# Seven-product (Strassen-Winograd) multiplication for four up-projection pairs, with the residual parked in DRAM and the SBUF pools and PSUM ring rearranged to make room

A Trainium2 kernel in Tile, reviewed for correctness before it was run.

## The reference

~~~python
import jax, jax.numpy as jnp
from jax import lax
import numpy as np
D_MODEL = 1024
BATCH = 1
SEQ = 512
DEPTH = 1
CHUNK = 64
CONV_WIDTH = D_MODEL // 2
CONV_GROUPS = 8
CONV_K = 3
ATTN_HEADS = 8
HEAD_DIM = 64
ATTN_WIDTH = ATTN_HEADS * HEAD_DIM
N_BRANCH = 2
Q_BLOCK = 128
FFN_HIDDEN = 2816
FFN_CONV_K = 3
EPS = 1e-6
IN_SPLITS = (CONV_WIDTH, CONV_WIDTH, CONV_WIDTH, ATTN_WIDTH, ATTN_WIDTH, ATTN_WIDTH, ATTN_HEADS, N_BRANCH * D_MODEL)
IN_WIDTH = sum(IN_SPLITS)
kernel_name = "hybrid_gated_conv_fox_convffn"
def rms_norm(x, g):
    x32 = x.astype(jnp.float32)
    y = x32 * lax.rsqrt(jnp.mean(x32 * x32, axis=-1, keepdims=True) + EPS)
    return y.astype(x.dtype) * g
def causal_dwconv(x, w):
    K = w.shape[0]
    S = x.shape[1]
    xp = jnp.pad(x, ((0, 0), (K - 1, 0), (0, 0)))
    y = xp[:, K - 1:K - 1 + S, :] * w[K - 1]
    for k in range(K - 1):
        y = y + xp[:, k:k + S, :] * w[k]
    return y
def forgetting_attention(q, k, v, log_f):
    B, S, H, hd = q.shape
    scale = 1.0 / np.sqrt(hd).astype(np.float32)
    F = jnp.cumsum(log_f, axis=1).transpose(0, 2, 1)
    qh = q.transpose(0, 2, 1, 3).astype(jnp.float32) * scale
    kh = k.transpose(0, 2, 1, 3).astype(jnp.float32)
    vh = v.transpose(0, 2, 1, 3).astype(jnp.float32)
    nb = S // Q_BLOCK
    q_blocks = qh.reshape(B, H, nb, Q_BLOCK, hd).transpose(2, 0, 1, 3, 4)
    fq_blocks = F.reshape(B, H, nb, Q_BLOCK).transpose(2, 0, 1, 3)
    k_pos = jnp.arange(S)
    def one_block(args):
        q_blk, fq_blk, i = args
        q_pos = i * Q_BLOCK + jnp.arange(Q_BLOCK)
        s = jnp.einsum('bhqd,bhkd->bhqk', q_blk, kh) + fq_blk[..., None] - F[:, :, None, :]
        s = jnp.where(k_pos[None, :] <= q_pos[:, None], s, -jnp.inf)
        p = jax.nn.softmax(s, axis=-1)
        return jnp.einsum('bhqk,bhkd->bhqd', p, vh)
    o = lax.map(one_block, (q_blocks, fq_blocks, jnp.arange(nb)))
    o = o.transpose(1, 0, 3, 2, 4).reshape(B, S, H * hd)
    return o.astype(q.dtype)
def setup_inputs(seed: int = 0) -> dict:
    key = jax.random.key(seed)
    ks = jax.random.split(key, 16)
    f32 = jnp.float32
    L = DEPTH
    x = jax.random.normal(ks[0], (BATCH, SEQ, D_MODEL), f32)
    norm_mix_g = 1.0 + 0.02 * jax.random.normal(ks[1], (L, D_MODEL), f32)
    w_in = jax.random.normal(ks[2], (L, D_MODEL, IN_WIDTH), f32) * D_MODEL ** -0.5
    b_f = 2.0 + 0.5 * jax.random.normal(ks[3], (L, ATTN_HEADS), f32)
    b_gate = 0.02 * jax.random.normal(ks[4], (L, N_BRANCH * D_MODEL), f32)
    conv_mix_w = jax.random.normal(ks[5], (L, CONV_K, CONV_WIDTH), f32) * CONV_K ** -0.5
    w_out_conv = jax.random.normal(ks[6], (L, CONV_WIDTH, D_MODEL), f32) * CONV_WIDTH ** -0.5
    w_out_attn = jax.random.normal(ks[7], (L, ATTN_WIDTH, D_MODEL), f32) * ATTN_WIDTH ** -0.5
    w_o = jax.random.normal(ks[8], (L, D_MODEL, D_MODEL), f32) * D_MODEL ** -0.5
    norm_ffn_g = 1.0 + 0.02 * jax.random.normal(ks[9], (L, D_MODEL), f32)
    w_up = jax.random.normal(ks[10], (L, D_MODEL, 2 * FFN_HIDDEN), f32) * D_MODEL ** -0.5
    conv_ffn_w = jax.random.normal(ks[11], (L, FFN_CONV_K, 2 * FFN_HIDDEN), f32) * FFN_CONV_K ** -0.5
    w_down = jax.random.normal(ks[12], (L, FFN_HIDDEN, D_MODEL), f32) * FFN_HIDDEN ** -0.5
    norm_f_g = 1.0 + 0.02 * jax.random.normal(ks[13], (D_MODEL,), f32)
    return {"x": x, "norm_mix_g": norm_mix_g, "w_in": w_in, "b_f": b_f, "b_gate": b_gate,
            "conv_mix_w": conv_mix_w, "w_out_conv": w_out_conv, "w_out_attn": w_out_attn,
            "w_o": w_o, "norm_ffn_g": norm_ffn_g, "w_up": w_up, "conv_ffn_w": conv_ffn_w,
            "w_down": w_down, "norm_f_g": norm_f_g}
def reference(x, norm_mix_g, w_in, b_f, b_gate, conv_mix_w, w_out_conv, w_out_attn,
              w_o, norm_ffn_g, w_up, conv_ffn_w, w_down, norm_f_g):
    B, S, _ = x.shape
    split_idx = list(np.cumsum(IN_SPLITS)[:-1])
    for l in range(DEPTH):
        h = rms_norm(x, norm_mix_g[l])
        proj = h @ w_in[l]
        cb, cc, cin, q, k, v, f_logit, g_logit = jnp.split(proj, split_idx, axis=-1)
        u = causal_dwconv(cc * cin, conv_mix_w[l])
        y_conv = (cb * u) @ w_out_conv[l]
        log_f = jax.nn.log_sigmoid((f_logit + b_f[l]).astype(jnp.float32))
        o = forgetting_attention(q.reshape(B, S, ATTN_HEADS, HEAD_DIM),
                                 k.reshape(B, S, ATTN_HEADS, HEAD_DIM),
                                 v.reshape(B, S, ATTN_HEADS, HEAD_DIM), log_f)
        y_attn = o @ w_out_attn[l]
        gates = jax.nn.sigmoid(g_logit + b_gate[l])
        g_conv, g_attn = jnp.split(gates, 2, axis=-1)
        x = x + (g_conv * y_conv + g_attn * y_attn) @ w_o[l]
        h = rms_norm(x, norm_ffn_g[l])
        up = causal_dwconv(h @ w_up[l], conv_ffn_w[l])
        a, b = jnp.split(up, 2, axis=-1)
        x = x + (jax.nn.silu(a) * b) @ w_down[l]
    return rms_norm(x, norm_f_g)
_drawn_inputs = setup_inputs
def setup_inputs(seed=0):
    import zlib
    import numpy as np
    out = dict(_drawn_inputs(seed))
    spreads = {}
    factors = {'norm_mix_g': 2.673, 'b_gate': 8.0, 'norm_ffn_g': 11.562, 'norm_f_g': 7.506}
    for name, (base, spread) in spreads.items():
        noise = np.random.default_rng([zlib.crc32(name.encode()), seed]).standard_normal(out[name].shape)
        drawn = base * np.exp(spread * noise) if base else spread * noise
        out[name] = __import__('jax').numpy.asarray(drawn.astype(out[name].dtype))
    for name, factor in factors.items():
        out[name] = (out[name] * factor).astype(out[name].dtype)
    return out
~~~

## The kernel before

This version passed the check below.

Parts that the change does not touch are left out, as marked.

~~~python
from contextlib import ExitStack
import concourse.bass as bass
import concourse.tile as tile
from concourse import mybir
from concourse.masks import make_identity
from concourse._compat import with_exitstack
F32 = mybir.dt.float32
F32R = mybir.dt.float32r
AF = mybir.ActivationFunctionType
ALU = mybir.AluOpType
P = 128
D = 1024
S = 512
KB = D // P
NT = S // P
H = 8
HD = 64
CW = 512
FFN = 2816
NP = FFN // P
EPS = 1e-6
AHEAD = 4
LOOK = 7
NRAW = AHEAD + 1
NWARM = 7
NPP = 4
NCT = 5
BIG = 1e30
PADL, PADR = 16, 120
G1, G2, GF, BG, CM, CF, BF = 0, 8, 16, 24, 40, 52, 184
ME, MO = 185, 186
NV = 187
VW = 4 * HD + H
PADW = {"h": 32, "l": 16}
PHASES = ((0, 12), (12, NP))
NG = 42
NF = 7
STEPS = (
    tuple(((i, q), (i, q + 1)) for i, q in ((0, 0), (0, 2), (1, 0), (1, 2), (0, 4), (1, 4)))
    + tuple(((i, q), (i, q + 1)) for i in (3, 2) for q in (0, 2, 4)),
    (
        ((2, 6), (2, 7)), ((2, 8), (2, 9)), ((0, 6), (0, 7)), ((2, 10), (0, 8)), ((0, 9), (0, 10)),
        ((1, 6), (1, 7)), ((1, 8), (1, 9)), ((1, 10),),
    ),
)
HELD = 2
GS = 2
NFF = len(STEPS[0]) + len(STEPS[1])
PLAIN = [(m, k) for m in (6, 7) for k in range(*PHASES[1])]
PCUTS = (0, 4, 12, 20)
@with_exitstack
def block_kernel(ctx, tc, xT, vecs, wv, win, wmix, wo, wup, wst, wdp, outT):
    nc = tc.nc
    PSUM = bass.MemoryType.PSUM
    cp = ctx.enter_context(tc.tile_pool(name="cp", bufs=1))
    wp = ctx.enter_context(tc.tile_pool(name="wp", bufs=2))
    ps = ctx.enter_context(tc.tile_pool(name="ps", bufs=1, space=PSUM))
    def keep(ins):
        return tc.keep_in_program_order(ins)
    def bank(i, name):
        return ps.tile([P, S], F32, tag=f"b{i}", name=name)
    def ring(*ids):
        st = [0]
        def f(name):
            st[0] += 1
            return bank(ids[(st[0] - 1) % len(ids)], name)
        return f
    vec = cp.tile([P, NV], F32, tag="vec", name="vec")
    def col(i):
        return vec[:, i : i + 1]
    ident = cp.tile([P, P], F32, tag="ident", name="ident")
    make_identity(nc, ident)
    ones = cp.tile([P, P], F32, tag="ones", name="ones")
    nc.vector.memset(ones, 1.0)
    tbl = cp.tile([4 * H, 1], F32, tag="tbl", name="tbl")
    nc.scalar.activation(tbl, ones[: 4 * H, :1], AF.Exp)
    warm = bank(7, "warm")
    for i in range(NWARM):
        keep(nc.tensor.matmul(warm[:, :P], ones, ones, start=True, stop=True))
    def wi(i):
        return (f"in{i}", win[i], D)
    conv_i = [[4 + i, 8 + i, i] for i in range(4)]
    qk_i = [[12 + i, 16 + i] for i in range(4)]
    early = qk_i[0] + qk_i[1]
    late = conv_i[0] + qk_i[2] + conv_i[1] + qk_i[3] + conv_i[2] + conv_i[3] + [20, 28]
    dsp = ctx.enter_context(tc.tile_pool(name="dsp", bufs=1, space=bass.MemoryType.DRAM))
    sums = {}
    groups = [[NFF + 2 * j, NFF + 2 * j + 1] for j in range(KB - GS)]
    ngate = len(groups)
    groups += [list(range(n, min(n + 2, NFF - 1))) for n in range(0, NFF - 1, 2)] + [[NFF - 1]]
    nstep = [len(d) for d in STEPS[0] + STEPS[1]] + [2] * (2 * (KB - GS))
    todo = []
    def group(i):
        ns = groups[i]
        t = dsp.tile([P, len(ns), D], F32, tag=f"sum{i}", name=f"sum{i}")
        for k, n in enumerate(ns):
            sums[n] = t[:, k, :]
        w = wst[ns[0] : ns[-1] + 1].rearrange("n p c -> p n c")
        h = nstep[ns[0]]
        w, f = ((lambda a, b, z=z: z[:, :, a * h * P // 2 : b * h * P // 2]) for z in (w, t))
        def copy(dst, src):
            return lambda: keep(nc.sync.dma_start(dst, src))
        def add(dst, src):
            return lambda: keep(nc.gpsimd.dma_start(dst, src, accum_op=ALU.add))
        return [
            copy(f(0, 4), w(6, 10)),
            add(f(0, 4), w(0, 4)),
            copy(f(4, 6), f(0, 2)),
            add(f(4, 6), w(2, 4)),
            copy(f(6, 8), f(4, 6)),
            add(f(6, 8), w(4, 6)),
        ]
    for i0, i1 in ((0, ngate), (ngate, len(groups))):
        for i in range(i0, i1, 3):
            todo += [op for ops in zip(*(group(x) for x in range(i, min(i + 3, i1)))) for op in ops]
    def tick():
        if todo:
            todo.pop(0)()
    def double(n):
        h = nstep[n]
        return [(f"P{n}", wst[n, :, : 3 * h * P], 3 * h * P), (f"F{n}", sums[n][:, : 4 * h * P], 4 * h * P)]
    def gate_n(j):
        return [NFF + 2 * (j - GS) + d for d in range(2)]
    stream = [(f"v{kb}", wv[kb], S + H) for kb in range(KB)]
    stream += [wi(i) for i in early + late]
    for j in range(KB):
        if 0 < j < GS:
            stream += [wi(20 + j), wi(28 + j)]
        elif j:
            for n in gate_n(j):
                stream += double(n)
        stream.append((f"mix{j}", wmix[j], D))
    stream += [(f"wo{j}", wo[j], D) for j in range(KB)]
    n = 0
    for ph, (j0, j1) in enumerate(PHASES):
        stream += [(f"up{j}", wup[j], D) for j in range(2 * j0, 2 * j1)]
        for _ in STEPS[ph]:
            stream += double(n)
            n += 1
    for c, (a, b) in enumerate(zip(PCUTS, PCUTS[1:])):
        stream.append((f"dp{c}", wdp[:, a * P : b * P], (b - a) * P))
    gs0 = [nm for nm, *_ in stream].index("mix0")
    raws, parts, order = [], [], {}
    later = []
    held = [0]
    def after_split():
        st = ExitStack()
        for ins in order.values():
            st.enter_context(tc.issue_after(ins))
        return st
    def load(upto):
        for k in range(len(raws), min(upto, len(stream) - 1) + 1):
            nm, src, ncol = stream[k]
            if held[0] == NRAW:
                return
            held[0] += 1
            raw = wp.tile([P, D], F32, tag="raw", name=f"raw_{nm}", bufs=NRAW)
# ... lines 158 to 160 left out
            else:
                keep(nc.sync.dma_start(raw[:, :ncol], src))
            raws.append(raw[:, :ncol])
    def run_later(k, us):
        n = 0
        while n < len(later):
            if later[n][0] <= k and later[n][1] <= us + 0.1:
                us -= later[n][1]
                with after_split():
                    later.pop(n)[3]()
            elif later[n][0] <= k:
                return
            else:
                n += 1
    def flush(banks=None):
        while any(banks is None or set(w[2]) & set(banks) for w in later):
            with after_split():
                later.pop(0)[3]()
    def split(hl=None):
        k = len(parts)
        if k == len(stream):
            return
        nm, _, ncol = stream[k]
        load(k + (LOOK if k >= gs0 else AHEAD))
        if k >= gs0 and (nm[0] in "imwu" or nm[0] == "F" and int(nm[1:]) % 2):
            tick()
        if hl is None:
            hl = []
            for x in "hl":
                if k == 0:
                    wp.tile([P, PADW[x]], F32, tag=f"pad{x}", name=f"pad_{x}")
                hl.append(wp.tile([P, D], F32R, tag=f"w{x}", name=f"w{x}_{nm}", bufs=2)[:, :ncol])
        hi, lo = hl
        raw = raws[k]
        if k == 0:
            for cs in (slice(0, VW), slice(VW, S + H)):
                keep(nc.vector.tensor_copy(hi[:, cs], raw[:, cs]))
        else:
            ins = nc.scalar.activation(hi, raw, AF.Copy)
            order["hi"] = ins.ins
            if k < KB:
                keep(ins)
        ins = nc.vector.tensor_sub(lo, raw, hi.bitcast(F32))
        order["lo"] = ins.ins
        if k < KB:
            keep(ins)
        held[0] -= 1
        parts.append((hi, lo))
        run_later(k, {"u": 1.7, "P": 1.6, "F": 0.75, "d": 0}.get(nm[0], 3.5))
    def chunk(name, hl=None):
        k = chunk.n
        chunk.n += 1
        assert stream[k][0] == name
        if len(parts) == k:
            split(hl)
        return parts[k]
    chunk.n = 0
    halves = [slice(0, S // 2), slice(S // 2, S)]
    def mm3(out, wh, wl, xh, xl, start, stop):
        n = out.shape[-1]
        cut = [slice(a, a + 2 * P) for a in range(0, n, 2 * P)] if n > 2 * P else [slice(0, n)]
        trio = ((wh, xh), (wl, xh), (wh, xl))
        for i, (w, x) in enumerate(trio):
            for c, cs in enumerate(cut):
                keep(nc.tensor.matmul(
                    out[:, cs], w, x[:, cs],
                    start=start and i == 0 and c == 0,
                    stop=stop and i == 2 and c == len(cut) - 1,
                ))
    def passes(prods, lead):
        todo = []
        for a, b in ((0, lead), (lead, len(prods))):
            if a == 0:
                todo += [(p, x) for p in prods[a:b] for x in (0, 2)] + [(p, 1) for p in prods[a:b]]
# ... lines 235 to 237 left out
        for (out, bk, wh, wl, xh, xl, opens, closes), x in todo:
            left.remove(bk)
            keep(nc.tensor.matmul(
                out, wl if x == 1 else wh, xl if x == 2 else xh,
                start=opens and bk not in seen, stop=closes and bk not in left,
            ))
            seen.add(bk)
    ex = cp.tile([P, NT], F32, tag="ex", name="ex")
    nc.gpsimd.memset(ex, -0.5)
    PROD = (
        (1, 0, 2, 0), (2, 1, 0, 0), (6, 2, 0, 1), (0, 6, 1, 0), (3, 3, 1, 1), (5, 4, 2, 1), (4, 5, 3, 0),
    )
    def place_of(f, s_, h=2):
        c = h * (f % 3 if f < 6 else 3) + s_
        return slice(c * P, (c + 1) * P)
    def pair(ns, form, banks):
        for d, n in enumerate(ns):
            for kind in "PF":
                wh, wl = chunk(f"{kind}{n}")
                out = []
                for s_ in range(2):
                    for f, g, b, h in PROD:
                        if (f < 3) == (kind == "P"):
                            cs = place_of(f, s_)
                            out.append((
                                banks[b][:, halves[h]], b, wh[:, cs], wl[:, cs], *form(2 * d + s_, g),
                                d == 0 and (kind == "P" or b == 3), d == 1 and kind == "F",
                            ))
                passes(out, len(out))
                if len(parts) == chunk.n:
                    split()
    def rstd_col(sums, n, bc, name):
        pc = bank(bc, f"pc_{name}")
        for i, sq in enumerate(sums):
            for t in range(n):
                keep(nc.tensor.matmul(
                    pc[:, t : t + 1], sq[:, t * P : (t + 1) * P], ones[:, 0:1],
                    start=i == 0 and t == 0, stop=i == len(sums) - 1 and t == n - 1,
                ))
        ms = cp.tile([P, NT], F32, tag="ms", name=f"ms_{name}", bufs=2)
        nc.vector.tensor_scalar(ms[:, :n], pc[:, :n], 1.0 / D, EPS, op0=ALU.mult, op1=ALU.add)
        rc = cp.tile([P, NT], F32, tag="rc", name=f"rc_{name}", bufs=2)
        nc.gpsimd.tensor_tensor(rc[:, :n], ms[:, :n], ex[:, :n], op=ALU.pow)
        return rc
    def rstd_bc(rc, n, bb, name):
        pb = bank(bb, f"pb_{name}")
        for t in range(n):
            keep(nc.tensor.matmul(
                pb[:, t * P : (t + 1) * P], rc[:, t : t + 1].to_broadcast([P, P]), ident,
                start=True, stop=True,
            ))
        return pb
    def rstd_sb(pb, name):
        rb = cp.tile([P, S], F32, tag="rb", name=f"rb_{name}")
        nc.scalar.activation(rb, pb, AF.Copy)
        return rb
    ab = ExitStack()
    abp = ab.enter_context(tc.tile_pool(name="abp", bufs=1))
    abp.tile([P, PADL], F32, tag="pad", name="pad_ab")
    xgh = abp.tile([P, KB, S], F32R, tag="xgh", name="xgh")
    xgl = abp.tile([P, KB, S], F32R, tag="xgl", name="xgl")
    oth = abp.tile([P, 4, S], F32R, tag="oth", name="oth")
    otl = abp.tile([P, 4, S], F32R, tag="otl", name="otl")
    ych = abp.tile([P, 4, S], F32R, tag="ych", name="ych")
    ycl = abp.tile([P, 4, S], F32R, tag="ycl", name="ycl")
    xqs = {}
    def x_load(q):
        xqs[q] = abp.tile([P, 2, S], F32, tag="xq", name=f"xq{q}", bufs=2)
        nc.gpsimd.dma_start(xqs[q], xT[:, 2 * q : 2 * q + 2, :])
    def x_sums(q):
        x = xqs[q]
        for i in range(2):
            nc.scalar.activation(x[:, i, :], x[:, i, :], AF.Copy, scale=col(G1 + 2 * q + i))
        (t1, t3), (t4, t2) = (b11, b12), (b21, b22) = [[x[:, i, h] for h in halves] for i in range(2)]
        nc.vector.tensor_sub(t1, b11, b12)
        nc.vector.tensor_sub(t3, b22, b12)
        nc.vector.scalar_tensor_tensor(t2, t1, -1.0, b22, op0=ALU.mult, op1=ALU.subtract)
        nc.vector.scalar_tensor_tensor(t4, t2, -1.0, b21, op0=ALU.mult, op1=ALU.subtract)
    at = ExitStack()
    ap = at.enter_context(tc.tile_pool(name="ap", bufs=1, side="right"))
    def ct(name):
        return ap.tile([P, S], F32, tag="ct", name=name, bufs=NCT)
    strip = ap.tile([P, S], F32, tag="strip", name="strip")
    nc.gpsimd.memset(strip, 0.0)
    nc.gpsimd.affine_select(
        out=strip[:, 3 * P :],
        in_=strip[:, 3 * P :],
# ... lines 325 to 330 left out
    vv = ap.tile([P, NT, 4, 2, P], F32R, tag="vv", name="vv")
# ... lines 332 to 336 left out
    def load_x(kb, cs=slice(0, S)):
        if kb == len(xs):
            if kb % 2 == 0:
                load_x.t = ap.tile([P, 2, S], F32, tag="qt" if kb < 4 else "ka", name=f"xs{kb}", bufs=2)
            xs.append(load_x.t[:, kb % 2, :])
        keep(nc.sync.dma_start(xs[kb][:, cs], xT[:, kb, cs]))
    x0 = ap.tile([P, S], F32, tag="pp", name="x0", bufs=NPP)[:, : S // 2 + KB]
    keep(nc.sync.dma_start(x0, vecs[:, NV:]))
    load(0)
    load_x(0, halves[1])
    for kb in range(1, AHEAD + 1):
        load_x(kb)
        load(kb)
    def x_of(kb, cs):
        return x0[:, : S // 2] if kb == 0 and cs.start == 0 and cs.stop == S // 2 else xs[kb][:, cs]
    def g1(kb):
        return x0[:, S // 2 + kb : S // 2 + kb + 1]
    def square_x(kb):
        if kb == 0:
            for h in halves:
                keep(nc.scalar.activation(ssq[:, h], x_of(0, h), AF.Square))
            return
        sq = ap.tile([P, S], F32, tag="pp", name=f"sq{kb}", bufs=NPP)
# ... lines 360 to 362 left out
    for kb in range(KB):
        cuts = halves if kb == 0 else [slice(0, S)]
        def x_hi():
            for cs in cuts:
                keep(nc.scalar.activation(xgh[:, kb, cs], x_of(kb, cs), AF.Copy, scale=g1(kb)))
        if kb == 1:
            x_hi()
        wh, wl = chunk(f"v{kb}")
        if AHEAD + kb < KB - 1:
            load_x(AHEAD + kb + 1)
        elif AHEAD + kb == KB - 1:
            keep(nc.sync.dma_start(vec, vecs[:, :NV]))
        if kb != 1:
            x_hi()
        for cs in cuts:
            keep(nc.vector.scalar_tensor_tensor(
                xgl[:, kb, cs], x_of(kb, cs), g1(kb), xgh.bitcast(F32)[:, kb, cs],
                op0=ALU.mult, op1=ALU.subtract,
            ))
        for i in squares[kb]:
            square_x(i)
        def vmm(t, x, w, start, stop, parts=(0, 1)):
            xt = x[:, kb, t * P : (t + 1) * P]
            if 0 in parts:
                keep(nc.tensor.matmul(pa[t][:, :VW], xt, w[:, :VW], start=start, stop=stop))
            if 1 in parts:
                keep(nc.tensor.matmul(
                    pb[t], xt, w[:, VW:], start=start and t % 2 == 0, stop=stop and t % 2 == 1
                ))
        trio = ((xgh, wh), (xgh, wl), (xgl, wh))
        if kb == 0:
            for i, (x, w) in enumerate(trio):
# ... lines 395 to 424 left out
    QB = [ap.tile([P, 2, S], F32R, tag=f"qb{i}", name=f"qb{i}") for i in range(2)]
    KBt = [ap.tile([P, 2, S], F32R, tag=f"kb{i}", name=f"kb{i}") for i in range(2)]
    AUX = (HD, 0)
# ... lines 428 to 432 left out
    QT, KA = {}, {}
    def put_f(dst, f0, eng):
        eng.dma_start(dst.bitcast(F32), fr[f0 : f0 + H + 1 : H, :].bitcast(F32))
    def evac_qk(pr, isq):
        def f(p):
# ... lines 438 to 443 left out
            a = ap.tile([P, 2, S], F32R, tag="qt" if isq else "ka", name=f"a_{nm}", bufs=2)
# ... lines 445 to 488 left out
    PT, PA = {}, {}
    KR = (HD + 4, P)
    def scores(pr, e, qb):
# ... lines 492 to 499 left out
        m = ap.tile([P, 4], F32, tag="m", name=f"m{pr}{e}{qb}", bufs=6)
# ... lines 501 to 503 left out
        pt = ap.tile([P, S], F32, tag="pp", name=f"pp{pr}{e}{qb}", bufs=NPP)
# ... lines 505 to 510 left out
    def transp(pr, e, qb):
        n = (qb + 1) * P
        half, r = qb // 2, qb % 2
        if r == 0:
            PT[pr, e, half] = [
                ap.tile([P, 2 * half + 2, 2 * P], F32R, tag=f"pt{x}{half}", name=f"pt{x}{pr}{e}{half}", bufs=2)
# ... lines 517 to 528 left out
    def attend(pr, half):
# ... lines 530 to 542 left out
        w = ap.tile([P, 2 * P], F32, tag="os", name=f"os{pr}{half}")
# ... lines 544 to 555 left out
    fr = ap.tile([4 * H, S], F32R, tag="fr", name="fr")
    zn = ap.tile([P, S], F32, tag="pp", name="zn", bufs=NPP)[:, : NT * 4 * H]
# ... lines 558 to 563 left out
    z, e, o = (ap.tile([n, S], F32, tag="pp", name=nm, bufs=NPP) for nm in ("fz", "fe", "fo"))
# ... lines 565 to 573 left out
    def forget_rows():
        hi = ap.tile([n, S], F32R, tag="ct", name="fh", bufs=NCT)
# ... lines 576 to 618 left out
    for idx in late:
# ... lines 620 to 622 left out
        else:
            ev = (evac_cb(i), evac_cc(i), evac_cin(i), evac_qk(i, True), evac_qk(i, False))[kind]
        fill += proj(idx, f"in{idx}", ev, acc)
    units = [(pr, e, qb) for pr in range(4) for hf in range(2) for qb in (2 * hf, 2 * hf + 1) for e in range(2)]
    LT, LA = 3, 5
    n = len(units)
    for i in range(n + LA):
        if i < n:
            scores(*units[i])
            tick()
        if i in (2, 6):
            x_load(i // 6)
        take = 1 if i < n + LA - 1 else len(fill)
        for _ in range(min(take, len(fill))):
            fill.pop(0)()
        if 0 <= i - LT < n:
            transp(*units[i - LT])
        if 0 <= i - LA < n:
            pr, e, qb = units[i - LA]
            if e == 1 and qb % 2 == 1:
                attend(pr, qb // 2)
        if i in (18, 26):
            with after_split():
                x_sums(i // 26)
    at.close()
    acc = ring(3, 4, 5, 6, 0, 1, 2, 7)
    gx = ExitStack()
    gxp = gx.enter_context(tc.tile_pool(name="gxp", bufs=1, side="right"))
    txh = gxp.tile([P, KB // 2, 4, 2 * P], F32R, tag="txh", name="txh")
    txl = gxp.tile([P, KB // 2, 4, 2 * P], F32R, tag="txl", name="txl")
    gxp.tile([P, PADR], F32, tag="pad", name="pad_gx")
    mg = ExitStack()
    mp = mg.enter_context(tc.tile_pool(name="mp", bufs=1))
    mh = mp.tile([P, KB, S], F32R, tag="mh", name="mh")
    ml = mp.tile([P, KB, S], F32R, tag="ml", name="ml")
    def mt(name):
        return mp.tile([P, S], F32, tag="mt", name=name, bufs=5)
    def x_parts(q):
        t = xqs.pop(q).rearrange("p a (h c) -> p (a h) c", h=2)
        nc.scalar.activation(txh[:, q], t, AF.Copy)
        nc.vector.tensor_sub(txl[:, q], t, txh.bitcast(F32)[:, q])
    def x_form(q, g):
        if g < 3:
            m, h = ((0, 0), (1, 0), (1, 1))[g]
            return xgh[:, 2 * q + m, halves[h]], xgl[:, 2 * q + m, halves[h]]
        i = (0, 3, 1, 2)[g - 3]
        return txh[:, q, i, :], txl[:, q, i, :]
    def evac_gate(idx, dst):
        def f(p):
            g = mt(f"g{idx}")
            nc.vector.tensor_mul(g, p, rb1)
            nc.scalar.activation(g, g, AF.Sigmoid, bias=col(BG + idx))
            dst.append(g)
        return f
    def gate_pair(j):
        p23, p45, p16, p7 = banks = [acc(f"gs{j}{i}") for i in range(4)]
        pair(gate_n(j), x_form, banks)
        while len(parts) < chunk.n + 2:
            split()
        a, z, b = mt(f"ga{j}"), mt(f"gz{j}"), mt(f"gb{j}")
        lo, hi = halves
        with after_split():
            nc.scalar.activation(z[:, lo], p16[:, lo], AF.Copy)
            nc.vector.tensor_add(z[:, hi], p16[:, hi], z[:, lo])
            nc.vector.tensor_add(a, p23, z)
            nc.vector.tensor_add(a[:, hi], p45[:, hi], a[:, hi])
            nc.vector.tensor_add(z[:, lo], p7[:, lo], z[:, hi])
            nc.vector.tensor_add(
                b.rearrange("p (h c) -> p h c", h=2), p45.rearrange("p (h c) -> p h c", h=2),
                z[:, lo].unsqueeze(1).to_broadcast([P, 2, 2 * P]),
            )
            nc.vector.tensor_mul(a, a, rb1)
# ... lines 695 to 702 left out
    for j in range(KB):
        gs = []
        if j == 0:
            evac_gate(0, gs)(gp[0])
            evac_gate(8, gs)(gp[1])
            with after_split():
                for q in range(2):
                    x_parts(q)
                    x_load(q + 2)
        elif j < GS:
            for c, ev in enumerate((evac_gate(j, gs), evac_gate(8 + j, gs))):
                run_all(proj(20 + 8 * c + j, f"g{c}{j}", ev, acc))
                with after_split():
                    x_sums(2 + c)
                    x_parts(2 + c)
        else:
            gs += gate_pair(j)
        wh, wl = chunk(f"mix{j}")
        yc, ya = acc(f"yc{j}"), acc(f"ya{j}")
        passes([
            (yc[:, cs], 0, wh[:, k * P : (k + 1) * P], wl[:, k * P : (k + 1) * P], ych[:, k, cs], ycl[:, k, cs],
             True, True)
            for k in range(4) for cs in halves
        ], 8)
        for k in range(4):
            ks = slice((4 + k) * P, (5 + k) * P)
            mm3(ya, wh[:, ks], wl[:, ks], oth[:, k, :], otl[:, k, :], k == 0, k == 3)
        if j >= GS:
            gate_act(j, *gs)
        a, b = gs
        nc.vector.tensor_mul(a, a, yc)
        nc.vector.tensor_mul(b, b, ya)
        nc.vector.tensor_add(a, a, b)
        nc.scalar.activation(mh[:, j, :], a, AF.Copy)
        nc.vector.tensor_sub(ml[:, j, :], a, mh.bitcast(F32)[:, j, :])
    gx.close()
    xp = ctx.enter_context(tc.tile_pool(name="xp", bufs=1, side="right"))
    x1 = xp.tile([P, KB, S], F32, tag="x1", name="x1")
    x1h = xp.tile([P, KB, S], F32R, tag="x1h", name="x1h")
    x1l = xp.tile([P, KB * S + PADR], F32R, tag="x1l", name="x1l")[:, : KB * S]
    x1l = x1l.rearrange("p (a b) -> p a b", b=S)
    ssq2 = xp.tile([P, S], F32, tag="ssq", name="ssq2")
    def square_into(ssq, x, first, pool, name):
        if first:
            nc.scalar.activation(ssq, x, AF.Square)
        else:
            sq = pool.tile([P, S], F32, tag="sq", name=name)
            nc.scalar.activation(sq, x, AF.Square)
            nc.gpsimd.tensor_add(ssq, ssq, sq)
    def lead(names, xh, xl, mid=None, late=None):
        w = [chunk(n) for n in names]
        p = [acc(f"p_{n}") for n in names]
        def part(i, kbs):
            for kb in kbs:
                ks = slice(kb * P, (kb + 1) * P)
                mm3(p[i], w[i][0][:, ks], w[i][1][:, ks], xh[:, kb, :], xl[:, kb, :], kb == 0, kb == KB - 1)
        part(0, range(KB - 1))
        if mid is not None:
            mid()
        part(1, range(4))
        part(0, (KB - 1,))
        part(1, range(4, KB))
        if late is not None:
            late()
        return p
    def block(name, xh, xl, lead=False):
        wh, wl = chunk(name)
        q = acc(f"p_{name}")
        for kb in range(KB):
            ks = slice(kb * P, (kb + 1) * P)
            if lead and kb < 2:
                if kb:
                    passes([
                        (q[:, cs], 0, wh[:, b], wl[:, b], xh[:, a, cs], xl[:, a, cs], True, False)
                        for a, b in enumerate((slice(0, P), ks)) for cs in halves
                    ], 4)
                continue
            mm3(q, wh[:, ks], wl[:, ks], xh[:, kb, :], xl[:, kb, :], kb == 0, kb == KB - 1)
        return q
    po = None
    for j in range(KB):
        if j == 0:
            po = lead(["wo0", "wo1"], mh, ml)
        p = po[j] if j < 2 else block(f"wo{j}", mh, ml)
        xr = mt(f"xr{j}")
        nc.gpsimd.dma_start(xr, xT[:, j, :])
        nc.vector.tensor_add(x1[:, j, :], p, xr)
        nc.scalar.activation(x1h[:, j, :], x1[:, j, :], AF.Copy, scale=col(G2 + j))
        nc.vector.scalar_tensor_tensor(
            x1l[:, j, :], x1[:, j, :], col(G2 + j), x1h.bitcast(F32)[:, j, :],
            op0=ALU.mult, op1=ALU.subtract,
        )
        square_into(ssq2, x1[:, j, :], j == 0, mp, f"sq2_{j}")
    mg.close()
    ab.close()
    fp = ctx.enter_context(tc.tile_pool(name="fp", bufs=1))
    fp.tile([P, PADL], F32, tag="pad", name="pad_f")
    gh = fp.tile([P, NG, 2 * P], F32R, tag="gh", name="gh")
    gl = fp.tile([P, NG, 2 * P], F32R, tag="gl", name="gl")
    halves_of = "p (h c) -> p h c"
    acc = ring(*range(6))
    ssq3 = xp.tile([P, S], F32, tag="ssq", name="ssq3")
    def place(ph, q):
        return (q - PHASES[ph][0] // 2) * (NF + ph)
    def up(j, rb2, pu=None):
        uu = []
        for s_ in range(2):
            p = pu[s_] if pu else block(f"up{2 * j + s_}", x1h, x1l, True)
            z = fp.tile([P, S], F32, tag="fz", name=f"fz{j}{s_}", bufs=2)
            nc.vector.tensor_mul(z, p, rb2)
            u = fp.tile([P, S], F32, tag="fu", name=f"fu{j}{s_}", bufs=3)
            taps(u, z, CF + 3 * (2 * j + s_))
            uu.append(u)
        return uu
    def glu(ph, j, uu):
        a, b = uu
        q, k = j // 2, len(parts) - 1
        g0 = place(ph, q)
        nc.scalar.activation(a, a, AF.Silu)
        if j % 2 == 0:
            ge = glu.even = fp.tile([P, 2, 2 * P], F32, tag="ge", name=f"ge{q}", bufs=2)
            keep(nc.gpsimd.tensor_mul(ge, a.rearrange(halves_of, h=2), b.rearrange(halves_of, h=2)))
            return
        flush()
        ge = glu.even
        go = fp.tile([P, 6, 2 * P], F32, tag="gr", name=f"go{q}")
        def mul(eng):
            return eng.tensor_mul(go[:, 0:2, :], a.rearrange(halves_of, h=2), b.rearrange(halves_of, h=2))
        if j + 1 < PHASES[ph][1]:
            keep(mul(nc.gpsimd))
        else:
            later.append((k + 3, 0.7, (("q", q),), lambda: mul(nc.vector)))
        b11, b12 = ge[:, 0, :], ge[:, 1, :]
        b21, b22, t1, t2, t3, t4 = (go[:, i, :] for i in range(6))
        def t13():
            nc.vector.tensor_sub(t1, b11, b12)
            nc.vector.tensor_sub(t3, b22, b12)
        def t24():
            nc.vector.scalar_tensor_tensor(t2, t1, -1.0, b22, op0=ALU.mult, op1=ALU.subtract)
            nc.vector.scalar_tensor_tensor(t4, t2, -1.0, b21, op0=ALU.mult, op1=ALU.subtract)
        def hl(src, gs):
            def f():
                nc.scalar.activation(gh[:, gs, :], src, AF.Copy)
                nc.vector.tensor_sub(gl[:, gs, :], src, gh.bitcast(F32)[:, gs, :])
            return f
        d = (2, 3, 4) if j + 1 < PHASES[ph][1] else (4, 5, 6)
        w = [(d[0], 0.85, t13), (d[0], 0.85, t24), (d[1], 0.7, hl(ge[:, : 1 + ph, :], slice(g0, g0 + 1 + NF * ph, NF)))]
        w += [(d[x > 0 and 2 or 1], 0.7, hl(go[:, x : x + 2, :], slice(g0 + 1 + x, g0 + 3 + x))) for x in (0, 4, 2)]
        for n, us, f in w:
            later.append((k + n, us, (("q", q),), f))
    th = [slice(0, 2 * P), slice(2 * P, S)]
    def split_next():
        if len(parts) == chunk.n and not stream[chunk.n][0].startswith("dp"):
            split()
    def combine(ph, i, banks, ids):
        m1, m2 = x1[:, 2 * i, :], x1[:, 2 * i + 1, :]
        p23, p45, p16, p7 = banks[0], banks[1], banks[2], banks[3][:, th[0]]
        t = {}
        def z1():
            t["z"] = fp.tile([P, S], F32, tag="fz", name=f"cz{ph}{i}", bufs=2)
            nc.scalar.activation(t["z"][:, th[0]], p16[:, th[0]], AF.Copy)
            nc.vector.tensor_add(t["z"][:, th[1]], p16[:, th[1]], t["z"][:, th[0]])
        def a1():
            nc.vector.tensor_add(m1, p23, m1)
        def u3():
            t["u"] = fp.tile([P, S], F32, tag="fz", name=f"cu{ph}{i}", bufs=2)[:, : 2 * P]
            nc.vector.tensor_add(t["u"], p7, t["z"][:, th[1]])
            nc.vector.tensor_add(m1[:, th[1]], p45[:, th[1]], m1[:, th[1]])
        def a2():
            nc.vector.tensor_sub(m2, m2, p45)
        def a3():
            nc.vector.tensor_add(m1, m1, t["z"])
        def a4():
            m2h = m2.rearrange(halves_of, h=2)
            nc.vector.tensor_sub(m2h, m2h, t["u"].unsqueeze(1).to_broadcast([P, 2, 2 * P]))
        for f, us, x in ((z1, 0.42, 2), (a1, 0.7, 0), (u3, 0.85, 3), (a2, 0.7, 1), (a3, 0.7, None), (a4, 0.7, None)):
            later.append((0, us, () if x is None else ids if x == 3 else (ids[x],), f))
        if ph == 1:
            for m in (2 * i, 2 * i + 1):
                later.append((0, 0.8, (), lambda m=m: final_square(m)))
    def final_square(m):
        y = x1[:, m, :]
        if final_square.first:
            final_square.first = False
            nc.scalar.activation(ssq3, y, AF.Square)
        else:
            sq = fp.tile([P, S], F32, tag="fu", name=f"sq3_{m}", bufs=3)
            nc.scalar.activation(sq, y, AF.Square)
            nc.vector.tensor_add(ssq3, ssq3, sq)
        nc.scalar.activation(y, y, AF.Copy, scale=col(GF + m))
    final_square.first = True
    X, Y = (6, 7, 0, 1), (2, 3, 4, 5)
    open_ = {}
    def down(ph, n0):
        sets = ({0: X, 1: Y, 3: X, 2: Y}, {0: X, 2: Y, 1: Y})[ph]
        todo, wants = [], {}
        for n, d in enumerate(STEPS[ph]):
            for kind in "PF":
                prods = []
                for s_, (i, q) in enumerate(d):
# ... lines 903 to 943 left out
    where = {}
    def fetch(c, hl=None):
        a, b = PCUTS[c], PCUTS[c + 1]
        w = chunk(f"dp{c}", hl)
        for n, mk in enumerate(PLAIN[a:b]):
            where[mk] = [x[:, n * P : (n + 1) * P] for x in w]
    SLOT = ((0, NF), (1, 2))
# ... lines 951 to 961 left out
    wx = fp.tile([P, 6, 2 * P], F32R, tag="gr", name="wx").rearrange("p a b -> p (a b)")
# ... lines 963 to 970 left out
    def fin_sum(t, m):
        y = x1[:, m6 + m, halves[t]]
        nc.vector.tensor_add(y, pd[t][m], y)
        sq = fp.tile([P, S], F32, tag="fu", name=f"sq3_{m}{t}", bufs=3)[:, : S // 2]
# ... lines 975 to 981 left out
    def fin_out(t, rc):
        hs = halves[t]
        pb = rstd_bc(rc, 2, (1, 4)[t], f"n3{t}")[:, : S // 2]
        rs = fp.tile([P, S], F32, tag="fu", name=f"rs{t}", bufs=3)[:, : S // 2]
# ... lines 986 to 1010 left out
_INS = ["xT", "vecs", "wv", "win", "wmix", "wo", "wup", "wst", "wdp"]
_OUTS = [((P, KB, S), "float32")]
def _layout(i):
# ... lines 1014 to 1033 left out
    cf = taps(i["conv_ffn_w"][0])
    cf = np.stack([cf[:, :NP], cf[:, NP:]], axis=2)
    vecs[:, CF : CF + 132] = cf.reshape(P, 132)
    for g, (me, mo) in enumerate(((1, 0), (0, 1), (-1, 0), (0, -1))):
# ... lines 1038 to 1043 left out
    wf = wi[:, o : o + H]
    win = np.concatenate([blocks(wi[:, : 3 * CW]), blocks(wqk), blocks(wi[:, o + H :])])
    wv = np.concatenate([wvv[:, : 4 * HD], wf, wvv[:, 4 * HD :]], axis=1).reshape(KB, P, S + H)
    wmix = np.concatenate([i["w_out_conv"][0], i["w_out_attn"][0]], axis=0)
    wup = blocks(i["w_up"][0])
    wup = np.stack([wup[:NP], wup[NP:]], axis=1).reshape(2 * NP, P, D)
    wdn = blocks(i["w_down"][0]).reshape(KB, P, NP, P)
    order = ((1, 1), (0, 0), (0, 1), (1, 0), (1, 0))
    wst = []
    for d in STEPS[0] + STEPS[1]:
        w = [wdn[2 * i + m, :, 2 * q + k] for m, k in order for i, q in d]
        w += [np.zeros_like(w[0])] * (10 - len(w))
        wst.append(np.concatenate(w, axis=1))
    for j in range(GS, KB):
        for d in range(2):
            w = [
                win[20 + 8 * m + j][:, (2 * q + k) * P : (2 * q + k + 1) * P]
                for m, k in order for q in (2 * d, 2 * d + 1)
            ]
            wst.append(np.concatenate(w, axis=1))
    wst = np.stack(wst)
    wdp = np.concatenate([wdn[m, :, k] for m, k in PLAIN], axis=1)
    return {
        "xT": x.T.reshape(KB, P, S).transpose(1, 0, 2),
        "vecs": vecs,
        "wv": wv,
        "win": win,
        "wmix": blocks(wmix),
        "wo": blocks(i["w_o"][0]),
        "wup": wup,
        "wst": wst,
        "wdp": wdp,
    }
def kernel(**inputs):
# ... lines 1078 to 1085 left out
    for name in _INS:
        a = _np.ascontiguousarray(laid[name])
        arrays[f"in_{name}_dram"] = a
        args.append(nc.dram_tensor(f"in_{name}_dram", a.shape, _mybir.dt.from_np(a.dtype), kind="ExternalInput").ap())
    for i, (shape, dtype) in enumerate(_OUTS):
        dt = _mybir.dt.from_np(_np.dtype(dtype))
        args.append(nc.dram_tensor(f"out_{i}_dram", shape, dt, kind="ExternalOutput").ap())
    with _tile.TileContext(nc) as tc:
        block_kernel(tc, *args)
    r = _run(nc, [arrays], core_ids=[0])
# ... lines 1096 to 1098 left out
~~~

## The change

Four of the FFN's up-projection column pairs (`UPS = (1, 4, 7, 10)`) move from the plain three-pass product to the seven-product form already used for the gates and the down projection. Their raw blocks are appended to `wst`, and the weight sums are formed in DRAM by the existing paced list of copy and accumulate DMAs. The activation sums of the normed residual are built during the `w_o` loop and overwrite the buffer of the first norm's operands, while the residual itself waits in DRAM as `x1d`. After the last such pair that buffer becomes `xg`, which holds the reloaded `x1` and a rotating scratch of eight slots.

~~~diff
--- before.py
+++ after.py
@@ -45,8 +45,10 @@
 )
 HELD = 2
 GS = 2
 NFF = len(STEPS[0]) + len(STEPS[1])
+UPS = (1, 4, 7, 10)
+NUP = NFF + 2 * (8 - GS)
 PLAIN = [(m, k) for m in (6, 7) for k in range(*PHASES[1])]
 PCUTS = (0, 4, 12, 20)
 @with_exitstack
 def block_kernel(ctx, tc, xT, vecs, wv, win, wmix, wo, wup, wst, wdp, outT):
@@ -86,10 +88,12 @@
     dsp = ctx.enter_context(tc.tile_pool(name="dsp", bufs=1, space=bass.MemoryType.DRAM))
     sums = {}
     groups = [[NFF + 2 * j, NFF + 2 * j + 1] for j in range(KB - GS)]
     ngate = len(groups)
+    groups += [[NUP + 2 * j, NUP + 2 * j + 1] for j in range(len(UPS))]
+    nup = len(groups)
     groups += [list(range(n, min(n + 2, NFF - 1))) for n in range(0, NFF - 1, 2)] + [[NFF - 1]]
-    nstep = [len(d) for d in STEPS[0] + STEPS[1]] + [2] * (2 * (KB - GS))
+    nstep = [len(d) for d in STEPS[0] + STEPS[1]] + [2] * (2 * (KB - GS) + 2 * len(UPS))
     todo = []
     def group(i):
         ns = groups[i]
         t = dsp.tile([P, len(ns), D], F32, tag=f"sum{i}", name=f"sum{i}")
@@ -109,17 +113,19 @@
             add(f(4, 6), w(2, 4)),
             copy(f(6, 8), f(4, 6)),
             add(f(6, 8), w(4, 6)),
         ]
-    for i0, i1 in ((0, ngate), (ngate, len(groups))):
+    for i0, i1 in ((0, ngate), (ngate, nup), (nup, len(groups))):
         for i in range(i0, i1, 3):
             todo += [op for ops in zip(*(group(x) for x in range(i, min(i + 3, i1)))) for op in ops]
     def tick():
         if todo:
             todo.pop(0)()
     def double(n):
         h = nstep[n]
         return [(f"P{n}", wst[n, :, : 3 * h * P], 3 * h * P), (f"F{n}", sums[n][:, : 4 * h * P], 4 * h * P)]
+    def up_n(j):
+        return [NUP + 2 * UPS.index(j) + d for d in range(2)]
     def gate_n(j):
         return [NFF + 2 * (j - GS) + d for d in range(2)]
     stream = [(f"v{kb}", wv[kb], S + H) for kb in range(KB)]
     stream += [wi(i) for i in early + late]
@@ -132,9 +138,14 @@
         stream.append((f"mix{j}", wmix[j], D))
     stream += [(f"wo{j}", wo[j], D) for j in range(KB)]
     n = 0
     for ph, (j0, j1) in enumerate(PHASES):
-        stream += [(f"up{j}", wup[j], D) for j in range(2 * j0, 2 * j1)]
+        for j in range(j0, j1):
+            if j in UPS:
+                for m in up_n(j):
+                    stream += double(m)
+            else:
+                stream += [(f"up{m}", wup[m], D) for m in (2 * j, 2 * j + 1)]
         for _ in STEPS[ph]:
             stream += double(n)
             n += 1
     for c, (a, b) in enumerate(zip(PCUTS, PCUTS[1:])):
@@ -205,9 +216,9 @@
         if k < KB:
             keep(ins)
         held[0] -= 1
         parts.append((hi, lo))
-        run_later(k, {"u": 1.7, "P": 1.6, "F": 0.75, "d": 0}.get(nm[0], 3.5))
+        run_later(k, 0.45 if nm[0] in "PF" and int(nm[1:]) >= NUP else {"u": 1.7, "P": 1.6, "F": 0.75, "d": 0}.get(nm[0], 3.5))
     def chunk(name, hl=None):
         k = chunk.n
         chunk.n += 1
         assert stream[k][0] == name
@@ -290,13 +301,17 @@
     def rstd_sb(pb, name):
         rb = cp.tile([P, S], F32, tag="rb", name=f"rb_{name}")
         nc.scalar.activation(rb, pb, AF.Copy)
         return rb
+    xfp = ctx.enter_context(tc.tile_pool(name="xfp", bufs=1))
+    xfp.tile([P, PADL], F32, tag="pad", name="pad_xf")
+    xf = xfp.tile([P, 4 * KB, 2 * P], F32R, tag="xf", name="xf")
+    xff = xf.bitcast(F32)
+    whole = "p (a h) c -> p a (h c)"
+    xgh, xgl = (xf[:, a : a + 2 * KB].rearrange(whole, h=2) for a in (0, 2 * KB))
+    tfh, tfl = xf[:, : 2 * KB], xf[:, 2 * KB :]
     ab = ExitStack()
     abp = ab.enter_context(tc.tile_pool(name="abp", bufs=1))
-    abp.tile([P, PADL], F32, tag="pad", name="pad_ab")
-    xgh = abp.tile([P, KB, S], F32R, tag="xgh", name="xgh")
-    xgl = abp.tile([P, KB, S], F32R, tag="xgl", name="xgl")
     oth = abp.tile([P, 4, S], F32R, tag="oth", name="oth")
     otl = abp.tile([P, 4, S], F32R, tag="otl", name="otl")
     ych = abp.tile([P, 4, S], F32R, tag="ych", name="ych")
     ycl = abp.tile([P, 4, S], F32R, tag="ycl", name="ycl")
@@ -375,9 +390,9 @@
         if kb != 1:
             x_hi()
         for cs in cuts:
             keep(nc.vector.scalar_tensor_tensor(
-                xgl[:, kb, cs], x_of(kb, cs), g1(kb), xgh.bitcast(F32)[:, kb, cs],
+                xgl[:, kb, cs], x_of(kb, cs), g1(kb), xff[:, 2 * kb : 2 * kb + 2].rearrange("p h c -> p (h c)")[:, cs],
                 op0=ALU.mult, op1=ALU.subtract,
             ))
         for i in squares[kb]:
             square_x(i)
@@ -655,9 +670,9 @@
     mp = mg.enter_context(tc.tile_pool(name="mp", bufs=1))
     mh = mp.tile([P, KB, S], F32R, tag="mh", name="mh")
     ml = mp.tile([P, KB, S], F32R, tag="ml", name="ml")
     def mt(name):
-        return mp.tile([P, S], F32, tag="mt", name=name, bufs=5)
+        return mp.tile([P, S], F32, tag="mt", name=name, bufs=9)
     def x_parts(q):
         t = xqs.pop(q).rearrange("p a (h c) -> p (a h) c", h=2)
         nc.scalar.activation(txh[:, q], t, AF.Copy)
         nc.vector.tensor_sub(txl[:, q], t, txh.bitcast(F32)[:, q])
@@ -736,9 +751,9 @@
         nc.scalar.activation(mh[:, j, :], a, AF.Copy)
         nc.vector.tensor_sub(ml[:, j, :], a, mh.bitcast(F32)[:, j, :])
     gx.close()
     xp = ctx.enter_context(tc.tile_pool(name="xp", bufs=1, side="right"))
-    x1 = xp.tile([P, KB, S], F32, tag="x1", name="x1")
+    x1d = dsp.tile([P, KB, S], F32, tag="x1d", name="x1d")
     x1h = xp.tile([P, KB, S], F32R, tag="x1h", name="x1h")
     x1l = xp.tile([P, KB * S + PADR], F32R, tag="x1l", name="x1l")[:, : KB * S]
     x1l = x1l.rearrange("p (a b) -> p a b", b=S)
     ssq2 = xp.tile([P, S], F32, tag="ssq", name="ssq2")
@@ -783,33 +798,80 @@
     for j in range(KB):
         if j == 0:
             po = lead(["wo0", "wo1"], mh, ml)
         p = po[j] if j < 2 else block(f"wo{j}", mh, ml)
-        xr = mt(f"xr{j}")
-        nc.gpsimd.dma_start(xr, xT[:, j, :])
-        nc.vector.tensor_add(x1[:, j, :], p, xr)
-        nc.scalar.activation(x1h[:, j, :], x1[:, j, :], AF.Copy, scale=col(G2 + j))
+        y = mt(f"xr{j}")
+        nc.gpsimd.dma_start(y, xT[:, j, :])
+        nc.vector.tensor_add(y, p, y)
+        nc.scalar.activation(x1h[:, j, :], y, AF.Copy, scale=col(G2 + j))
         nc.vector.scalar_tensor_tensor(
-            x1l[:, j, :], x1[:, j, :], col(G2 + j), x1h.bitcast(F32)[:, j, :],
-            op0=ALU.mult, op1=ALU.subtract,
+            x1l[:, j, :], y, col(G2 + j), x1h.bitcast(F32)[:, j, :], op0=ALU.mult, op1=ALU.subtract,
         )
-        square_into(ssq2, x1[:, j, :], j == 0, mp, f"sq2_{j}")
+        square_into(ssq2, y, j == 0, mp, f"sq2_{j}")
+        nc.gpsimd.dma_start(x1d[:, j, :], y)
+        q, i = divmod(j, 2)
+        if i == 0:
+            xs2 = mp.tile([P, 4, 2 * P], F32, tag="xs2", name=f"xs2{q}", bufs=2)
+        nc.scalar.activation(xs2[:, 2 * i : 2 * i + 2].rearrange("p h c -> p (h c)"), y, AF.Copy, scale=col(G2 + j))
+        if i:
+            t1, t3, t4, t2 = b11, b12, b21, b22 = [xs2[:, a] for a in range(4)]
+            nc.vector.tensor_sub(t1, b11, b12)
+            nc.vector.tensor_sub(t3, b22, b12)
+            nc.vector.scalar_tensor_tensor(t2, t1, -1.0, b22, op0=ALU.mult, op1=ALU.subtract)
+            nc.vector.scalar_tensor_tensor(t4, t2, -1.0, b21, op0=ALU.mult, op1=ALU.subtract)
+            qs = slice(4 * q, 4 * q + 4)
+            nc.scalar.activation(tfh[:, qs], xs2, AF.Copy)
+            nc.vector.tensor_sub(tfl[:, qs], xs2, xff[:, qs])
     mg.close()
     ab.close()
     fp = ctx.enter_context(tc.tile_pool(name="fp", bufs=1))
-    fp.tile([P, PADL], F32, tag="pad", name="pad_f")
     gh = fp.tile([P, NG, 2 * P], F32R, tag="gh", name="gh")
     gl = fp.tile([P, NG, 2 * P], F32R, tag="gl", name="gl")
     halves_of = "p (h c) -> p h c"
-    acc = ring(*range(6))
+    acc = ring(4, 5, 6, 7, 0, 1, 2, 3)
     ssq3 = xp.tile([P, S], F32, tag="ssq", name="ssq3")
     def place(ph, q):
         return (q - PHASES[ph][0] // 2) * (NF + ph)
+    def fz(name):
+        fz.n += 2
+        a = 2 * KB + fz.n % (2 * KB)
+        return xg[:, a : a + 2].rearrange("p h c -> p (h c)")
+    fz.n = 0
+    xg = x1 = None
+    def x1_form(q, g):
+        if g < 3:
+            m, h = ((0, 0), (1, 0), (1, 1))[g]
+            return x1h[:, 2 * q + m, halves[h]], x1l[:, 2 * q + m, halves[h]]
+        i = 4 * q + (0, 3, 1, 2)[g - 3]
+        return tfh[:, i], tfl[:, i]
+    def up_pair(j):
+        nonlocal xg, x1
+        p23, p45, p16, p7 = banks = [acc(f"us{j}{i}") for i in range(4)]
+        pair(up_n(j), x1_form, banks)
+        z = fp.tile([P, S], F32, tag="fu", name=f"uz{j}", bufs=3)
+        u = fp.tile([P, S], F32, tag="fu", name=f"uu{j}", bufs=3)[:, : S // 2]
+        lo, hi = halves
+        with after_split():
+            nc.scalar.activation(z[:, lo], p16[:, lo], AF.Copy)
+            nc.vector.tensor_add(z[:, hi], p16[:, hi], z[:, lo])
+            nc.vector.tensor_add(u, p7[:, lo], z[:, hi])
+            nc.vector.tensor_add(z[:, hi], p45[:, hi], z[:, hi])
+            nc.vector.tensor_add(p23, p23, z)
+            p45h = p45.rearrange(halves_of, h=2)
+            nc.vector.tensor_add(p45h, p45h, u.unsqueeze(1).to_broadcast([P, 2, S // 2]))
+        if j == UPS[-1]:
+            xg = xfp.tile([P, 4 * KB, 2 * P], F32, tag="xf", name="xg")
+            x1 = xg[:, : 2 * KB].rearrange(whole, h=2)
+            for a in range(0, KB, 4):
+                nc.gpsimd.dma_start(x1[:, a : a + 4, :], x1d[:, a : a + 4, :])
+        return p23, p45
     def up(j, rb2, pu=None):
         uu = []
+        if j in UPS:
+            pu = up_pair(j)
         for s_ in range(2):
             p = pu[s_] if pu else block(f"up{2 * j + s_}", x1h, x1l, True)
-            z = fp.tile([P, S], F32, tag="fz", name=f"fz{j}{s_}", bufs=2)
+            z = p if j < PHASES[1][0] else fz(f"fz{j}{s_}")
             nc.vector.tensor_mul(z, p, rb2)
             u = fp.tile([P, S], F32, tag="fu", name=f"fu{j}{s_}", bufs=3)
             taps(u, z, CF + 3 * (2 * j + s_))
             uu.append(u)
@@ -858,15 +920,15 @@
         m1, m2 = x1[:, 2 * i, :], x1[:, 2 * i + 1, :]
         p23, p45, p16, p7 = banks[0], banks[1], banks[2], banks[3][:, th[0]]
         t = {}
         def z1():
-            t["z"] = fp.tile([P, S], F32, tag="fz", name=f"cz{ph}{i}", bufs=2)
+            t["z"] = fz(f"cz{ph}{i}")
             nc.scalar.activation(t["z"][:, th[0]], p16[:, th[0]], AF.Copy)
             nc.vector.tensor_add(t["z"][:, th[1]], p16[:, th[1]], t["z"][:, th[0]])
         def a1():
             nc.vector.tensor_add(m1, p23, m1)
         def u3():
-            t["u"] = fp.tile([P, S], F32, tag="fz", name=f"cu{ph}{i}", bufs=2)[:, : 2 * P]
+            t["u"] = fz(f"cu{ph}{i}")[:, : 2 * P]
             nc.vector.tensor_add(t["u"], p7, t["z"][:, th[1]])
             nc.vector.tensor_add(m1[:, th[1]], p45[:, th[1]], m1[:, th[1]])
         def a2():
             nc.vector.tensor_sub(m2, m2, p45)
@@ -1060,8 +1122,15 @@
                 win[20 + 8 * m + j][:, (2 * q + k) * P : (2 * q + k + 1) * P]
                 for m, k in order for q in (2 * d, 2 * d + 1)
             ]
             wst.append(np.concatenate(w, axis=1))
+    for j in UPS:
+        for d in range(2):
+            w = [
+                wup[2 * j + m][:, (2 * q + k) * P : (2 * q + k + 1) * P]
+                for m, k in order for q in (2 * d, 2 * d + 1)
+            ]
+            wst.append(np.concatenate(w, axis=1))
     wst = np.stack(wst)
     wdp = np.concatenate([wdn[m, :, k] for m, k in PLAIN], axis=1)
     return {
         "xT": x.T.reshape(KB, P, S).transpose(1, 0, 2),
~~~

## The check

The check is the build for the chip, then a run in the instruction-level simulator with its race detector on. The run must end, and the outputs must be finite and agree with the reference within bounds. The ways it can end:

A. it passes
B. a data race: two accesses to the same memory (SBUF, PSUM or DRAM) that nothing orders, a PSUM bank conflict among them
C. a semaphore race: a wait that different increments can meet, or an increment or clear that is not ordered with a wait and can change what the wait sees
D. deadlock or hang: instructions wait on each other for ever, whether the build finds the cycle, the simulator stops, or the run times out
E. NaN or inf turns up in an output or on the way
F. wrong values: finite, but they differ from the reference by more than the check allows
G. a read of memory that was never written or still holds another tile's data, or an access out of bounds
H. the build refuses the kernel: no space, an operand or instruction that the hardware rules do not allow, or a check of the builder such as low-precision accumulation
I. the chip stops the program with an error

## The review, before the run

**Weight sums in DRAM (highest risk).** `F{n}` loads from `sums[n]`, which only the closures in `todo` write. `tick()` pops one closure per call, and nothing ties the load of `F{n}` to its group having been issued. Tile can order a read only behind writes that precede it in the code, so the counts decide.

Each group has 6 ops.
- Before: 6 gate groups + 11 FFN groups = 102 ops.
- After: 4 up groups stand between them, so 126 ops. Gates are 0–35, ups 36–59, FFN 60–125.

Visible ticks after the change:
- 32 in attention.
- `mix0`, `in21`, `in29`, `mix1`: 36 in all.
- F-odd and `mix` for j=2..7: 48.
- Eight `wo`: 56.
- Phase 0 now has 16 `up` chunks and 4 odd F chunks (F33, F35, F37, F39), where it had 24 `up` chunks: 76.
- `F1..F11` odd: 82. Phase 1 `up`: 102. `F13..F19` odd: 106.

106 ticks cannot issue 126 ops. The old version had 110 ticks for 102 ops. The new chunks are named P/F, so the change adds 24 ops and loses 4 ticks.

Deadlines: `held[0] == NRAW` caps loading, so `split(k)` loads up to k+4, and the load precedes the tick.
- `F32` is loaded at `wo7`, after 55 ops. Its group ends at op 51, which is safe. The other up groups end by op 59, also safe.
- `F0` is loaded at the split of `F39`, after 73 ops (0–72). Its group's last add is op 75, so it reads an unfinished sum.
- `F6` is loaded at the split of `F4`, after 78 ops (0–77). Its group's first op is 78, so nothing in that DRAM tile has been written in code order.
- `F18` and `F19` use ops 114–125, which are never issued. Those tiles are read and have no writer at all.

In the old version group [0,1] ended at op 51, about 26 ticks before its load, so the old order was sound. Only ticks in code that is left out could rescue the new one. None of the visible parts needs such ticks.

**SBUF space.** Closed for the visible tags. In the `w_o` phase, dropping `x1` (16384 B) pays for four more `mt` (8192 B) and two `xs2` (8192 B). In the FFN phase `xfp` 32832 + `fp` 102400 + `xp` 35296 + `wp` and `cp` comes to about 211.6 KB, the same as the old `w_o` phase.

**`xf` to `xg`.** One tag, one slot. The last readers of `xf` are the matmuls of pair 10. `xg` is first written by the `x1d` loads emitted after them, so Tile orders the handover. All eight `x1d` rows are stored in the `w_o` loop.

**`fz` scratch.** Offsets run from 16 to 30 in steps of 2, in bounds. About four allocations fall between `z1` and the flush in the odd `glu`, fewer than eight.

**PSUM.** Phase 0 makes 16 + 16 = 32 `acc` calls. Pair 10 uses 6,7,0,1, and pair 11 uses 2,3. The in-place adds have one PSUM input and 4-byte output, which the Trainium skill's PSUM page allows on VectorE.

**`z = p` into `taps`.** Legal only if `taps` stays off GpSimd; its body is not shown.

**Algebra and layout.** `xs2` holds t1,t3,t4,t2, and `(0, 3, 1, 2)[g - 3]` matches. `u` is taken before `z[:, hi]` is changed. The `wst` append order matches `up_n`. Numerics follow the gate path.

**`fu` slots.** Three slots now serve `uz`, `uu` and two `u`. The previous pair is freed by the GpSimd multiply, so they only wait.

Least trust: the pacing of `todo` through `tick()` against `load()`. The likely first symptom is a read of a sum tile that was never written. The simulator could also report this as NaN.

A 9%, B 2%, C 1%, D 9%, E 18%, F 6%, G 46%, H 8%, I 1%

Forecast: G.

## The result

The version produced NaN or inf.

~~~text
NonfiniteError: sum13_97 has 131072 nan elements, 100%
~~~

## The repair

A later version passed the same check. Against the failing version:

~~~diff
--- before.py
+++ after.py
@@ -109,20 +109,20 @@
         return [
             copy(f(0, 4), w(6, 10)),
             add(f(0, 4), w(0, 4)),
             copy(f(4, 6), f(0, 2)),
             add(f(4, 6), w(2, 4)),
             copy(f(6, 8), f(4, 6)),
             add(f(6, 8), w(4, 6)),
         ]
     for i0, i1 in ((0, ngate), (ngate, nup), (nup, len(groups))):
-        for i in range(i0, i1, 3):
-            todo += [op for ops in zip(*(group(x) for x in range(i, min(i + 3, i1)))) for op in ops]
+        for i in range(i0, i1, 4):
+            todo += [op for ops in zip(*(group(x) for x in range(i, min(i + 4, i1)))) for op in ops]
     def tick():
         if todo:
             todo.pop(0)()
     def double(n):
         h = nstep[n]
         return [(f"P{n}", wst[n, :, : 3 * h * P], 3 * h * P), (f"F{n}", sums[n][:, : 4 * h * P], 4 * h * P)]
     def up_n(j):
         return [NUP + 2 * UPS.index(j) + d for d in range(2)]
     def gate_n(j):
@@ -189,18 +189,20 @@
                 later.pop(0)[3]()
     def split(hl=None):
         k = len(parts)
         if k == len(stream):
             return
         nm, _, ncol = stream[k]
         load(k + (LOOK if k >= gs0 else AHEAD))
         if k >= gs0 and (nm[0] in "imwu" or nm[0] == "F" and int(nm[1:]) % 2):
             tick()
+            if nm[0] == "u":
+                tick()
         if hl is None:
             hl = []
             for x in "hl":
                 if k == 0:
                     wp.tile([P, PADW[x]], F32, tag=f"pad{x}", name=f"pad_{x}")
                 hl.append(wp.tile([P, D], F32R, tag=f"w{x}", name=f"w{x}_{nm}", bufs=2)[:, :ncol])
         hi, lo = hl
         raw = raws[k]
         if k == 0:
@@ -639,18 +641,20 @@
             ev = (evac_cb(i), evac_cc(i), evac_cin(i), evac_qk(i, True), evac_qk(i, False))[kind]
         fill += proj(idx, f"in{idx}", ev, acc)
     units = [(pr, e, qb) for pr in range(4) for hf in range(2) for qb in (2 * hf, 2 * hf + 1) for e in range(2)]
     LT, LA = 3, 5
     n = len(units)
     for i in range(n + LA):
         if i < n:
             scores(*units[i])
             tick()
+            if i % 2:
+                tick()
         if i in (2, 6):
             x_load(i // 6)
         take = 1 if i < n + LA - 1 else len(fill)
         for _ in range(min(take, len(fill))):
             fill.pop(0)()
         if 0 <= i - LT < n:
             transp(*units[i - LT])
         if 0 <= i - LA < n:
             pr, e, qb = units[i - LA]
@@ -865,19 +869,22 @@
                 nc.gpsimd.dma_start(x1[:, a : a + 4, :], x1d[:, a : a + 4, :])
         return p23, p45
     def up(j, rb2, pu=None):
         uu = []
         if j in UPS:
             pu = up_pair(j)
         for s_ in range(2):
             p = pu[s_] if pu else block(f"up{2 * j + s_}", x1h, x1l, True)
             z = p if j < PHASES[1][0] else fz(f"fz{j}{s_}")
-            nc.vector.tensor_mul(z, p, rb2)
+            if s_ and j in UPS:
+                nc.vector.scalar_tensor_tensor(z, p, -1.0, rb2, op0=ALU.mult, op1=ALU.mult)
+            else:
+                nc.vector.tensor_mul(z, p, rb2)
             u = fp.tile([P, S], F32, tag="fu", name=f"fu{j}{s_}", bufs=3)
             taps(u, z, CF + 3 * (2 * j + s_))
             uu.append(u)
         return uu
     def glu(ph, j, uu):
         a, b = uu
         q, k = j // 2, len(parts) - 1
         g0 = place(ph, q)
         nc.scalar.activation(a, a, AF.Silu)
~~~

## Which parts matter

Each of these was run through the same check:

- the repair without its part at lines 118 to 119 (from `for i in range(i0, i1, 3):`) of the failing version: passed the check
- only the part of the repair at lines 198 to 198 (from `if hl is None:`) of the failing version: gave wrong values ("output 0 (1, 512, 1024): relative error 7.883e-01 (under 2e-2 is asked for); farthest at (0, 110, 525): 0.6821604371070862 for -34.29692077636719")
- the repair without its part at lines 874 to 874 (from `nc.vector.tensor_mul(z, p, rb2)`) of the failing version: gave wrong values ("output 0 (1, 512, 1024): relative error 7.883e-01 (under 2e-2 is asked for); farthest at (0, 110, 525): 0.6821604371070862 for -34.29692077636719")
- only the part of the repair at lines 118 to 119 (from `for i in range(i0, i1, 3):`) of the failing version: produced NaN or inf, as before
- only the part of the repair at lines 648 to 648 (from `if i in (2, 6):`) of the failing version: produced NaN or inf, as before
- only the part of the repair at lines 874 to 874 (from `nc.vector.tensor_mul(z, p, rb2)`) of the failing version: produced NaN or inf, as before

## Why

Two separate faults came in with the change. The message comes from the first.

**Pacing.** The weight sums are formed in DRAM by closures in `todo`, and each `tick()` pops one. Nothing ties the load of `F{n}`, which reads `sums[n]`, to its group having been popped. Only the counts keep them in order.
- With `UPS`, `todo` grows from 102 to 126 ops. The gates take 0–35, the up groups 36–59 and the FFN groups 60–125.
- `split` ticks only for `nm[0] in "imwu"` or an odd `F`. Each up pair moved to the seven-product form swaps two ticking `up` chunks for one odd `F`, so the visible ticks fall from 110 to 106.

`sum13` is the group of `F6` and `F7`, because the FFN groups start at index 10. With groups interleaved by three, its six ops are 78, 81, 84, 87, 90 and 93.

`held[0] == NRAW` limits loading, so `F6` is loaded in the split of `F4`. By then the visible ticks number 76 up to the end of the phase-0 up chunks, plus `F1` and `F3`. That is 78, so ops 0–77 are issued and nothing of `sum13` is. The load reads 128 × 1024 = 131072 elements, all still the simulator's NaN fill, which is the printed count and "100%".

By the same count the loads of `F0` to `F5` each precede the last `add` of their group. Those sums were incomplete but finite, so they raised no error first.

**Sign.** `up_pair` returns `p45` as the second projection with a plus sign. In the same algebra `combine` does `nc.vector.tensor_sub(m2, m2, p45)` and subtracts `u` as well, so that output comes out negated. For the four `UPS` pairs, `b` in `glu` had the wrong sign.

**The repair.**
- The second `tick()` for `nm[0] == "u"` removes the NaN. Alone it gave finite wrong values, with exactly the figures of the repair without the sign line. It adds 16 ticks in phase 0 and 20 in phase 1, so 94 ops are issued at the load of `F6`, and op 93 is the last that `sum13` needs. The total becomes 142 for 126 ops. This cures the order and does not merely quiet the check, although with grouping by three the margin at `F6` is zero.
- The `scalar_tensor_tensor(z, p, -1.0, rb2, ...)` line cures the second fault. Without it the repair gave a relative error of 7.883e-01. Alone it left the NaN.
- Interleaving by four is not needed, since the repair passed without it. Alone it left the NaN.
- The extra attention ticks alone left NaN. They also give 94 ops at the load of `F6`, but only 122 in total. By the count, ops 122–125 are then never issued and `F18` reads an unwritten part of its sum. The tile in that run is not printed. These ticks add margin, and the run of the `split` part alone shows that they are not needed for correct sums.

The smallest repair that this supports is the extra tick for `up` chunks plus the sign line. That pair by itself was not run.

**Not settled.** Ticks in left-out code are not visible. The printed tile and the 100% NaN fit a count with none. The repair without the attention ticks was not run.

## On a chip

Both faults would do harm on a chip. By the code, the loads would carry incomplete sums or whatever bytes the DRAM scratch held into the down projection, and the second up projection of four pairs would be negated, giving wrong numbers with no certain sign of error. This rests on the code; no skill page describes unwritten DRAM.

## The review in hindsight

The review found the cause of the message by counting ops against ticks. It stated that "`F6` is loaded at the split of `F4`, after 78 ops (0–77). Its group's first op is 78", which is the tile the tool named.

It then forecast G rather than E. The unwritten DRAM tile is read here as the source of a DMA, and the simulator fills it with NaN, so a non-finite value is the natural first symptom. The review mentions that report but gives it 18%.

It missed the second fault. "Algebra and layout" checks the order of the `xs2` quarters and that `u` is taken before `z[:, hi]` changes. It takes for granted that the two outputs have the same sign, and adds "Numerics follow the gate path." `combine` is printed and subtracts both `p45` and `u` from `m2`, while `m1` is only added to. Comparing `up_pair` with it line by line would have shown the negation. The run without the sign line confirms that fault.

## What to carry to other kernels

When background work is paced by a counter and nothing ties it to its consumer, recount the ops queued against the ticks given at each consumer's load whenever a change adds work or renames the items that tick. Check the total too: here more ticks early met the first deadline by the count, but still left NaN when used alone. When a matrix algorithm is reused at a new site, carry over the sign convention of every output from the existing site. A fix for the first error can expose a second, independent one.
